# A change to a kernel

A Trainium2 kernel in Tile. Each change is traced through the code before it is run; then its result is given, and at the end why.

## The inputs

From the reference program:

~~~python
D_MODEL = 1024
BATCH = 1
SEQ = 512
DEPTH = 2
GRID_W = 64
CTX_LEN = 256
EPS = 1e-6
D_MIX = D_MODEL
D_FF = 4 * D_MODEL
N_MOD = 6
S5_WIDTH = D_MIX // 4
S5_GROUP = 16
S5_GROUPS = S5_WIDTH // S5_GROUP
S5_STATE = 64
GDN_HEAD = 64
GDN_HEADS = (D_MIX - S5_WIDTH) // (2 * GDN_HEAD)
GDN_WIDTH = GDN_HEADS * GDN_HEAD
GDN_CONV = 5
GDN_CHUNK = 64
RWKV_HEAD = 64
RWKV_WIDTH = D_MIX - S5_WIDTH - GDN_WIDTH
RWKV_HEADS = RWKV_WIDTH // RWKV_HEAD
DECAY_LORA = 64
ICLR_LORA = 64
GATE_LORA = 128
RWKV_GN_EPS = 64e-5
S5_COLS = S5_WIDTH
GDN_COLS = 4 * GDN_WIDTH + 4 * GDN_HEADS
RWKV_COLS = 3 * RWKV_WIDTH + 2 * DECAY_LORA + 2 * ICLR_LORA + GATE_LORA
IN_COLS = S5_COLS + GDN_COLS + RWKV_COLS
kernel_name = 'hybrid_s5_gdn_rwkv7_prefix_dit'
f32 = jnp.float32
_first_inputs = setup_inputs
_narrow_inputs = setup_inputs
~~~

The reference program's inputs, by name, type and shape:

~~~text
x: float32 [1, 512, 1024]
c: float32 [1, 1024]
ctx: float32 [1, 256, 1024]
c_ctx: float32 [1024]
mod_w: float32 [2, 1024, 6144]
mod_b: float32 [2, 6144]
norm_mix: float32 [2, 1024]
norm_mlp: float32 [2, 1024]
norm_final: float32 [1024]
w_in: float32 [2, 1024, 3352]
w_out: float32 [2, 1024, 1024]
s5_b_re: float32 [2, 16, 64, 16]
s5_b_im: float32 [2, 16, 64, 16]
s5_c_re: float32 [2, 16, 16, 64]
s5_c_im: float32 [2, 16, 16, 64]
s5_d: float32 [2, 256]
s5_a_re: float32 [2, 2, 16, 64]
s5_a_im: float32 [2, 2, 16, 64]
s5_log_dt: float32 [2, 2, 16]
s5_glu_w: float32 [2, 256, 256]
s5_glu_b: float32 [2, 256]
gdn_conv: float32 [2, 5, 1152]
gdn_a_log: float32 [2, 2, 6]
gdn_dt_bias: float32 [2, 2, 6]
gdn_norm: float32 [2, 64]
rwkv_mu: float32 [2, 1536]
rwkv_w0: float32 [2, 2, 384]
rwkv_w_up: float32 [2, 2, 64, 384]
rwkv_a0: float32 [2, 2, 384]
rwkv_a_up: float32 [2, 2, 64, 384]
rwkv_g_up: float32 [2, 128, 384]
rwkv_k_k: float32 [2, 384]
rwkv_k_a: float32 [2, 384]
rwkv_r_k: float32 [2, 6, 64]
rwkv_ln_w: float32 [2, 384]
rwkv_ln_b: float32 [2, 384]
mlp_w1: float32 [2, 1024, 4096]
mlp_w2: float32 [2, 4096, 1024]
~~~

## The kernel

This version passes the check below. Parts that the changes do not touch are left out, as marked.

~~~python
import math
from contextlib import ExitStack, contextmanager
import concourse.bass as bass
import concourse.tile as tile
from concourse import mybir
from concourse._compat import with_exitstack
F32 = mybir.dt.float32
F32R = mybir.dt.float32r
I32 = mybir.dt.int32
AF = mybir.ActivationFunctionType
OP = mybir.AluOpType
AX = mybir.AxisListType
P = 128
D = 1024
KT = 8
CT = 256
LT = 512
T = CT + LT
EPS = 1e-6
GN_EPS = 64e-5
DECAY = math.exp(-0.5)
TAGS = {"s": (516, 6), "g1": (256, 3), "r1": (128, 3), "carry": (128, 6), "gup": (128, 2),
        "td": (24, 4), "tp": (24, 4), "tq": (24, 4), "tg": (24, 4), "tr": (24, 4), "t5": (8, 6), "wc": (24, 4),
        "solve": (2048, 1)}
UNIT, UNITS, PAGES = 256, 8, 18
PLAIN, ROUND, OWN = range(3)
CHAIN, LEVEL, READ, PREP, S5, DENSE, FILL = range(7)
WHERE = (0, 0, 0, 0, 0, 3, 0, 0, 0, 0, 0, 0)
CONST = {}
_o = 0
for _n, _w in (("ident", 128), ("lt_f", 128), ("lt_b", 128), ("p_f", 128), ("p_b", 128),
               ("ones", 128), ("mr", 128), ("rm", 256), ("bo2", 2),
               ("sel2", 128), ("cent", 128), ("bo128", 128), ("scan", 512)):
    CONST[_n] = (_o, _w)
    _o += _w
CONST_W = _o
COLS = {}
_o = 0
for _n, _w in (("mod_b", 48), ("norm_mix", 8), ("norm_mlp", 8), ("mu", 12), ("w0", 6), ("a0", 6),
               ("k_k", 3), ("k_a", 3), ("r_k", 3), ("ln_w", 3), ("ln_b", 3), ("gnorm", 1),
               ("conv", 45), ("d", 2), ("glu_b", 2), ("are", 16), ("aim", 16), ("ldt", 16),
               ("dtb", 12), ("alog", 12), ("nfin", 8)):
    COLS[_n] = (_o, _w)
    _o += _w
COLS_W = _o
Y_ORDER = (0, 1, 2, 5, 3, 6, 4, 7)
HALVES = (slice(0, 64), slice(64, 128))
S5_W = 256 + 256 + 512 + 256 + 388
class Part:
    def __init__(self, tok, n, g):
        self.tok, self.n, self.g, self.nc, self.nt = tok, n, g, n // 64, n // 128
    def chunk(self, d, n):
        return self.nc - 1 - n if d else n
    def chunks(self, d, n0, n1):
        if d == 0:
            return slice(n0, n1)
        return slice(self.nc - 1 - n0, self.nc - n1 - 1 if n1 < self.nc else None, -1)
CTX, LAT = Part(0, CT, 1), Part(CT, LT, 0)
class Page:
    def __init__(self, t, kind, rank):
        self.t, self.kind, self.rank, self.owner = t, kind, [rank] * UNITS, [0] * UNITS
class Kern:
    def __init__(self, tc, ctx, a, out):
        self.tc, self.nc, self.ctx, self.a, self.out = tc, tc.nc, ctx, a, out
        nc = self.nc
        pool = lambda name, bufs, **k: ctx.enter_context(tc.tile_pool(name=name, bufs=bufs, **k))
        self.cp = pool("cp", 1)
        self.wp = pool("wp", 1)
        self.lp = pool("lp", 1)
        self.sp = pool("sp", 1)
        self.pp = pool("pp", 2, space=bass.MemoryType.PSUM)
        self.dr = pool("dr", 2, space=bass.MemoryType.DRAM)
        self.consts = self.cp.tile([P, CONST_W], F32, tag="consts", name="consts")
        nc.sync.dma_start(self.consts, a["consts"])
        for n, (o, w) in CONST.items():
            setattr(self, n, self.consts[:, o:o + w])
        self.mr3 = self.mr.rearrange("p (d i) -> p d i", d=2)
        self.rm3 = self.rm.rearrange("p (d i) -> p d i", d=2)
        self.mhalf = self.cp.tile([P, 12], F32, tag="mhalf", name="mhalf")
        nc.gpsimd.memset(self.mhalf, -0.5)
        self.uid = 0
        self.pages, self.scopes, self.now = [], [], 0.0
        self.rank = {}
        self.plain = PLAIN
        self.turn = 0
        self.more = iter(())
    @contextmanager
    def prio(self, c):
        tc = self.tc
        before = tc.cur_priority
        tc.cur_priority = self.rank.get(c, c * 1000000)
        yield
        self.rank[c] = tc.cur_priority
        tc.cur_priority = before
    def nm(self, s):
        self.uid += 1
        return f"{s}_{self.uid}"
    def tile(self, tag, w, p=P, dt=F32):
        full, bufs = TAGS[tag]
        t = self.sp.tile([P, full], dt, tag=tag, name=self.nm(tag), bufs=bufs)
        return t[:p, :w]
    def d(self, w):
        return self.tile("s", w)
    def new_page(self, kind, rank):
        t = self.sp.tile([P, UNIT * UNITS], (F32, F32R)[kind], tag="page", name=self.nm("page"), bufs=PAGES)
        with self.prio(CHAIN):
            one = t[:, 0:1]
            if kind == ROUND:
                self.nc.vector.tensor_copy(one, self.ident[:, 0:1])
            else:
                self.nc.gpsimd.memset(one, 0.0)
        self.pages.append(Page(t, kind, rank))
    def set_rounded(self, count):
        if not self.pages:
            for i in range(PAGES):
                self.new_page(ROUND if i < count else PLAIN, -1)
            return
        k = sum(p.kind == ROUND for p in self.pages)
        kind = PLAIN if k < count else ROUND
        free = sorted((p for p in self.pages if p.kind == kind and None not in p.rank), key=lambda p: max(p.rank))
        gone = free[:abs(k - count)]
        assert len(gone) == abs(k - count)
        for p in gone:
            self.pages.remove(p)
            self.new_page(1 - kind, max(max(p.rank), self.now + 0.5))
    def own(self, count, late, pieces):
        free = sorted((p for p in self.pages if p.kind == PLAIN and None not in p.rank), key=lambda p: max(p.rank))[:count]
        assert len(free) == count
        for p in free:
            p.kind = OWN
        more = True
        while more:
            self.plain = OWN
            with self.prio(S5):
                more = next(pieces, True) is None
            self.plain = PLAIN
            if more:
                yield
        for p in free:
            p.kind, p.rank = PLAIN, [self.now + late] * UNITS
    def s(self, w, p=P, keep=None, kind=None):
        if kind is None:
            kind = self.plain
        u = -(-w // UNIT)
        keep = self.scopes[-1] if keep is None else keep
        best = None
        for pg in self.pages:
            if pg.kind != kind:
                continue
            for o in range(0, UNITS - u + 1):
                r = pg.rank[o:o + u]
                if None in r:
                    continue
                near = slice(o // 4 * 4, (o + u + 3) // 4 * 4)
                others = [w for x, w in zip(pg.rank[near], pg.owner[near]) if x is None]
                cross = lambda w: (o + u - 1) // w - o // w - (u - 1) // w
                cost = (cross(4) + cross(2), math.floor(max(r)), sum(w != id(keep) for w in others), math.floor(max(r) * 5),
                        -len(others), o)
                if best is None or cost < best[0]:
                    best = (cost, pg, o)
        if best is None:
            raise MemoryError(f"arena: {u} units, " + " ".join("".join(".x"[x is None] for x in q.rank) for q in self.pages if q.kind == kind))
        _, pg, o = best
        pg.rank[o:o + u], pg.owner[o:o + u] = [None] * u, [id(keep)] * u
        keep.append((pg, o, u))
        return pg.t[:p, o * UNIT:o * UNIT + w]
    @contextmanager
    def scope(self):
        self.scopes.append([])
        yield
        self.release(self.scopes.pop())
    def release(self, kept):
        for pg, o, u in kept:
            pg.rank[o:o + u] = [self.now] * u
        kept.clear()
    def wide(self, tag, dt=F32):
        return self.wp.tile([P, 512], dt, tag=tag, name=self.nm(tag), bufs=3)
    def ps(self, tag, w=512):
        t = self.pp.tile([P, 512], F32, tag=tag, name=self.nm(tag), bufs=len(tag) == 1 and 2 or 1)
        return t[:, :w]
    def scratch(self, tag, shape, bufs=2):
        return self.dr.tile(shape, F32, tag=tag, name=self.nm("dr"), bufs=bufs)
    def load_layer(self, l):
        nc, a = self.nc, self.a
        cols = self.lp.tile([P, COLS_W], F32, tag="cols", name=self.nm("cols"), bufs=2)
        nc.sync.dma_start(cols, a["cols"][l])
        col = {n: cols[:, o:o + w] for n, (o, w) in COLS.items()}
        ncol = self.lp.tile([P, 96], F32, tag="ncol", name=self.nm("ncol"), bufs=2)
        o = [0]
        def derived(n, w, src, a, b):
            x = ncol[:, o[0]:o[0] + w]
            o[0] += w
            nc.vector.tensor_scalar(x, src, a, b, OP.mult, OP.add)
            col[n] = x
        derived("omu", 12, col["mu"], -1.0, 1.0)
        derived("hka", 3, col["k_a"], 0.5, 0.0)
        derived("omka", 3, col["k_a"], -0.5, 1.0)
        derived("hw0", 6, col["w0"], 0.5, 0.0)
        derived("ha0", 6, col["a0"], 0.5, 0.0)
        derived("hconv", 45, col["conv"], 0.5, 0.0)
        derived("hnorm", 1, col["gnorm"], 0.5, 0.0)
        derived("hglu", 2, col["glu_b"], 0.5, 0.0)
        nega = ncol[:, o[0]:o[0] + 12]
        nc.scalar.activation(nega, col["alog"], AF.Exp)
        nc.vector.tensor_scalar(nega, nega, -1.0, None, OP.mult)
        col["nega"] = nega
        mod = self.lp.tile([P, 48, 2], F32, tag="mod", name=self.nm("mod"), bufs=2)
        return col, mod
    def weight(self, src, eng):
        nc = self.nc
        self.turn += 1
        low = {"p": nc.gpsimd, "v": nc.vector}[eng[self.turn % len(eng)]]
        st, hi, lo = [x[:, :src.shape[-1]] for x in (self.wide("wl"), self.wide("wh", F32R), self.wide("wo", F32R))]
        nc.sync.dma_start(st, src)
        nc.scalar.copy(hi, st)
        low.tensor_tensor(lo, st, hi.bitcast(F32), OP.subtract)
        return hi, lo
    def rows(self, src, eng):
        hi, lo = [x.rearrange("p (k n) -> p k n", k=4) for x in self.weight(src.rearrange("p k n -> p (k n)"), eng)]
        return [(hi[:, k], lo[:, k]) for k in range(4)]
    def split(self, dst, src):
        nc = self.nc
        hi, lo = dst
        nc.scalar.copy(hi, src)
        nc.vector.tensor_tensor(lo, src, hi.bitcast(F32), OP.subtract)
    def new_act(self, n, keep=None):
        return [self.s(n, keep=keep, kind=ROUND) for _ in range(2)]
    def product(self, ps, w, acts, first=True, last=True, fresh=False):
        nc = self.nc
        terms = [[(hi, ah), (lo, ah), (hi, al)] for (hi, lo), (ah, al) in zip(w, acts)]
        order = sum(terms, []) if not fresh else sum([t[:2] for t in terms], []) + [t[2] for t in terms]
        for i, (x, y) in enumerate(order):
            nc.tensor.matmul(ps, x, y, start=(first and i == 0), stop=(last and i == len(order) - 1))
    def dense(self, src, acts, n, eng, fresh=False):
        ps = self.ps("d", n)
        for k in (0, 4):
            self.product(ps, self.rows(src[:, k:k + 4], eng), acts[k:k + 4], k == 0, k == 4, fresh)
        return ps
    def rows_rstd(self, ps, n, scale, eps, tag):
        nc = self.nc
        v = self.tile(tag, n)
        nc.vector.tensor_scalar(v, ps, scale, eps, OP.mult, OP.add)
        r = self.tile(tag, n)
        nc.gpsimd.tensor_tensor(r, v, self.mhalf[:, :n], OP.pow)
        return r
    def bcast(self, r, w, sel, nt, tag, rt):
        nc = self.nc
        pt = self.ps(tag, nt * 128)
        for i in range(nt):
            nc.tensor.transpose(pt[:w, i * 128:(i + 1) * 128], r[:, i * w:(i + 1) * w], self.ident)
        nc.scalar.copy(rt[:w], pt[:w])
        ps = self.ps(tag, nt * 128)
        nc.tensor.matmul(ps, sel, rt[:w], start=True, stop=True)
        return ps
    def head_rstd(self, sq, nt, scale, eps, tag, small):
        nc = self.nc
        ps = self.ps(tag, 2 * nt)
        for t in range(nt):
            nc.tensor.matmul(ps[:, 2 * t:2 * t + 2], sq[:, t * 128:(t + 1) * 128], self.bo2, start=True, stop=True)
        r = self.rows_rstd(ps, 2 * nt, scale, eps, small)
        return self.bcast(r, 2, self.sel2[:2], nt, tag, self.s(nt * 128, 2))
    def solve(self, probs, nc_):
# ... lines 263 to 267 left out
        def blocks(dram, store):
            dr = dram.rearrange("(j h k x) a b -> j h k a x b", j=len(probs), h=2, k=2)
            for j, (blk, _) in enumerate(probs):
                for h in range(2):
                    for k in range(2):
                        p0 = 64 * h + 32 * k
                        sb = blk(h)[p0:p0 + 32].rearrange("p n d i -> p (n d) i")[:, :, k * 32:k * 32 + 32]
                        nc.sync.dma_start(*((dr[j, h, k], sb) if store else (sb, dr[j, h, k])))
        dn = new("dn")
        blocks(dn, True)
        w = self.tile("solve", 2048)
# ... lines 279 to 326 left out
    def gdn_gates(self, bgs, part, col):
        nc = self.nc
        nt, q = part.nt, 6 * part.nc
        ps = self.ps("d", 24 * nt)
# ... lines 331 to 333 left out
        gt = self.lp.tile([P, 288], F32, tag="gates", name=self.nm("gates"), bufs=2)
# ... lines 335 to 368 left out
        src = pq[:, 3 * q:].rearrange("p (f d c) -> p f d c", f=3, d=2)
# ... lines 370 to 372 left out
    def conv(self, ps, i, n, col):
        nc = self.nc
        cp = self.d(n + 4)
# ... lines 376 to 385 left out
        return acc
    def transposed(self, src, nt, tag):
        p = self.ps(tag, nt * 128)
        for t in range(nt):
            self.nc.tensor.transpose(p[:, t * 128:(t + 1) * 128], src[:, t * 128:(t + 1) * 128], self.ident)
        return p
    def by_head(self, p, nt, flip, keep):
        nc = self.nc
        o = self.s(nt * 128, keep=keep).rearrange("p (c v) -> p c v", v=64)
        for h in range(2):
            for r, rs in enumerate(HALVES):
                nc.scalar.copy(o[HALVES[1 - h if flip else h], r::2], p[rs].rearrange("p (t h v) -> p t h v", t=nt, h=2)[:, :, h])
        return o
# ... lines 399 to 418 left out
    def rwkv_shared(self, x, i, n):
        nc = self.nc
        if i == 1:
            return x
        t = self.d(n)
        nc.scalar.activation(t, x, AF.Tanh, scale=(1.0, None, 0.5)[i])
        if i == 2:
            nc.vector.tensor_scalar(t, t, 0.5, 0.5, OP.mult, OP.add)
        return t
    def cmul(self, eng, o, x, y, t, conj=False):
        tt = eng.tensor_tensor
        (orr, oi), (xr, xi), (yr, yi), (t0, t1) = o, x, y, t
        tt(t0, xr, yr, OP.mult)
        tt(t1, xi, yi, OP.mult)
        tt(orr, t0, t1, OP.add if conj else OP.subtract)
        tt(t0, xi, yr, OP.mult)
        tt(t1, xr, yi, OP.mult)
        tt(oi, t0, t1, OP.subtract if conj else OP.add)
    def s5_tables(self, l, col, tags):
        nc, v = self.nc, self.nc.vector
        tk = self.scratch("tk", [8, P, S5_W])
        rho_k = self.lp.tile([P, 16], F32, tag="rho", name=self.nm("rho"), bufs=2)
        self.s5k[l] = tk, rho_k
        kept, turn = [], [0]
        def bank(w=512):
            turn[0] ^= 1
            return self.ps(tags[turn[0]], w)
# ... lines 446 to 450 left out
        def new(k=1):
            n[0] += k
            return w[:, n[0] - 1] if k == 1 else w[:, n[0] - k:n[0]]
        stt, ts, tt = v.scalar_tensor_tensor, v.tensor_scalar, v.tensor_tensor
        sc5 = self.s(80)
        sc = [sc5[:, 16 * i:16 * i + 16] for i in range(5)]
        BIG = 12582912.0
        def rnd(o, x, f):
            ts(o, x, f, BIG, OP.mult, OP.add)
            ts(o, o, BIG, None, OP.subtract)
# ... lines 461 to 500 left out
        def double(s, cm):
            s2, c2 = new(), new()
            stt(s2, cm, 1.0, s, OP.add, OP.mult)
            ts(s2, s2, 2.0, None, OP.mult)
            stt(c2, s, -2.0, s, OP.mult, OP.mult)
            return s2, c2
# ... lines 507 to 547 left out
        for i, src in enumerate((pr, pi)):
# ... lines 549 to 568 left out
        for d in range(2):
# ... lines 570 to 579 left out
            while p < 96:
# ... lines 581 to 585 left out
                if p < 96:
                    nr, ni = self.tile('t5', 8), self.tile('t5', 8)
                    self.cmul(v, (nr, ni), (ur, ui), (ur, ui), (self.tile('t5', 8), self.tile('t5', 8)))
# ... lines 589 to 634 left out
    def s5_mixer(self, l):
# ... lines 636 to 638 left out
        parts = (CTX, LAT)
        col = self.par[l][0]
        src = [[self.pd[l, p][j] for p in parts] for j in range(2)]
# ... lines 642 to 645 left out
        def load(hh):
            x = self.s(T)
            for part, s in zip(parts, src[hh]):
                nc.sync.dma_start(x[:, part.tok:part.tok + part.n], s)
            return x
        for hh in range(2):
# ... lines 652 to 671 left out
            for gg in range(4):
# ... lines 673 to 690 left out
                for d in range(2):
# ... lines 692 to 699 left out
                    tt(a2, a2, b2, OP.subtract)
                    rho = rho_k[:, 8 * d + gp:8 * d + gp + 1].to_broadcast([P, 96])
                    for c, x in enumerate((a, a2)):
                        e = 96 * d
# ... lines 704 to 716 left out
                for g2, rs in enumerate(HALVES):
                    py = self.ps("d", 96)
                    nc.tensor.matmul(py, ml[:, g2], u[:, gg * 2 + g2], start=True, stop=False)
                    for d in range(2):
                        nc.tensor.matmul(py, pr[rs, d], ro[0][rs, d], start=False, stop=False)
                        nc.tensor.matmul(py, pi[rs, d], ro[1][rs, d], start=False, stop=(d == 1))
                    nc.scalar.copy(yg[:, gg * 2 + g2], py)
                self.release(work)
                yield
            z = self.s(T, keep=kept)
            with self.scope():
                x = load(hh)
                yt = [self.s(512, 96).rearrange("p (j g c) -> p j g c", g=8, j=4) for _ in range(2)]
                for g0 in (0, 4):
                    ps = self.ps("d")
                    for g in range(4):
                        nc.tensor.transpose(ps[:96, g * 128:(g + 1) * 128], yg[:, g0 + g], self.ident)
                    sv = ps[:96].rearrange("p (g j c) -> p j g c", g=4, j=8)
                    for i in range(2):
                        nc.scalar.copy(yt[i][:, :, g0:g0 + 4], sv[:, 4 * i:4 * i + 4])
                yield
                for i in range(2):
                    ps = self.ps("d", 384).rearrange("p (j n) -> p j n", j=4)
                    for j in range(4):
                        nc.tensor.transpose(ps[:, j], yt[i][:, j].rearrange("p g c -> p (g c)"), self.ident[:96, :96])
                    v.scalar_tensor_tensor(z.rearrange("p (n j) -> p j n", j=8)[:, 4 * i:4 * i + 4],
                                           x.rearrange("p (n j) -> p j n", j=8)[:, 4 * i:4 * i + 4],
# ... lines 744 to 747 left out
                nc.gpsimd.tensor_tensor(w, w, z, OP.mult)
                nc.scalar.activation(w, w, AF.Tanh, scale=math.sqrt(2.0 / math.pi))
                nc.gpsimd.tensor_scalar(w, w, 0.5, 0.5, OP.mult, OP.add)
                tt(z, z, w, OP.mult)
                zs.append(z)
            self.release(yk)
            yield
        with self.scope():
            gluw = self.s(512).rearrange("p (k n) -> p k n", k=2)
            nc.sync.dma_start(gluw, self.a["gluw"][l])
            for hh in range(2):
                o = self.s(T)
                for part in parts:
                    c = slice(part.tok, part.tok + part.n)
                    ps = self.ps("d", part.n)
                    for kk in range(2):
                        nc.tensor.matmul(ps, gluw[:, kk, hh * 128:(hh + 1) * 128], zs[kk][:, c], start=(kk == 0), stop=(kk == 1))
                    nc.scalar.activation(o[:, c], ps, AF.Tanh, scale=0.5, bias=col["hglu"][:, hh:hh + 1])
                v.scalar_tensor_tensor(o, o, 1.0, zs[hh], OP.add, OP.mult)
                nc.gpsimd.tensor_scalar(o, o, 0.5, None, OP.mult)
                for part, dst in zip(parts, y[hh]):
                    if dst is not None:
                        nc.sync.dma_start(dst, o[:, part.tok:part.tok + part.n])
        self.release(kept)
    def silu_c(self):
        nc = self.nc
        c = self.d(2 * KT).rearrange("p (k c) -> p k c", k=KT)
        sg = self.cp.tile([P, KT, 2], F32, tag="sc", name="sc")
        nc.sync.dma_start(c, self.a["cT"])
        nc.vector.tensor_scalar(c, c, 0.5, None, OP.mult)
        nc.scalar.activation(sg, c, AF.Tanh)
        nc.vector.scalar_tensor_tensor(sg, sg, 1.0, c, OP.add, OP.mult)
        parts = self.cp.tile([P, KT, 4], F32R, tag="scp", name="scp")
        self.split((parts[:, :, 0:2], parts[:, :, 2:4]), sg)
        self.sc, self.scp = sg, parts
    def mods(self, l, groups, eng):
        nc = self.nc
        col, mod = self.par[l]
        for g in groups:
            ps = self.ps("d")
            for k in range(KT):
                if k % 4 == 0:
                    next(self.more, None)
                src = self.a["mod_w"][l, g][:, k]
                if eng is None:
                    with self.scope():
                        st = self.s(512)
                        nc.sync.dma_start(st, src)
                        nc.tensor.matmul(ps[:2], self.sc[:, k], st, start=(k == 0), stop=(k == KT - 1))
                    continue
                hi, lo = self.weight(src, eng)
                nc.tensor.matmul(ps[:4], self.scp[:, k], hi, start=(k == 0), stop=False)
                nc.tensor.matmul(ps[:2], self.scp[:, k, 0:2], lo, start=False, stop=(k == KT - 1))
            row = self.d(512)
            r = 2 if eng is None else 4
            nc.scalar.copy(row[:r], ps[:r])
            pt = self.ps("d", 4 * r).rearrange("p (j c) -> p j c", j=4)
            for j in range(4):
                nc.tensor.transpose(pt[:, j], row[:r, j * 128:(j + 1) * 128], self.ident[:r, :r])
            m = mod[:, 4 * g:4 * g + 4]
            nc.vector.tensor_tensor(m, pt[:, :, 0:2], col["mod_b"][:, 4 * g:4 * g + 4].unsqueeze(2).to_broadcast([P, 4, 2]), OP.add)
            if eng is not None:
                nc.vector.tensor_tensor(m, m, pt[:, :, 2:4], OP.add)
    def rstd(self, x, part):
        nc = self.nc
        n, nt = part.n, part.nt
        acc = None
        for k in range(KT):
            sq = self.d(n)
            nc.scalar.activation(sq, x[k], AF.Square)
            if acc is None:
                acc = sq
            else:
                nc.vector.tensor_tensor(acc, acc, sq, OP.add)
        ps = self.ps("d", 2 * nt)
        for t in range(nt):
            nc.tensor.matmul(ps[:, 2 * t:2 * t + 2], acc[:, t * 128:(t + 1) * 128], self.bo2, start=True, stop=True)
        v = self.tile("td", nt)
        nc.vector.tensor_reduce(v, ps.rearrange("p (t h) -> p t h", h=2), AX.X, OP.add)
        r = self.rows_rstd(v, nt, 1.0 / D, EPS, "td")
        return self.bcast(r, 1, self.ones[0:1], nt, "d", self.d(n))
    def norm(self, x, part, gain, mod=None, sh=0, rs=None):
        nc, n = self.nc, part.n
        if rs is None:
            rs = self.rstd(x, part)
        if mod is not None:
            ab = self.lp.tile([P, KT, 2], F32, tag="ab", name=self.nm("ab"), bufs=2)
            nc.vector.scalar_tensor_tensor(ab, mod[:, sh + 8:sh + 16], 1.0, gain.unsqueeze(2).to_broadcast([P, KT, 2]),
                                           OP.add, OP.mult)
            gain = ab[:, :, part.g]
        for k in range(KT):
            h = self.d(n)
            nc.vector.scalar_tensor_tensor(h, x[k], gain[:, k:k + 1], rs, OP.mult, OP.mult)
            yield h
    def act_norm(self, x, part, gain, mod, sh, rs=None):
        nc, acts = self.nc, []
        for k, h in enumerate(self.norm(x, part, gain, mod, sh, rs)):
            hi, lo = self.new_act(part.n)
            shift = mod[:, sh + k, part.g:part.g + 1]
            nc.scalar.activation(hi, h, AF.Identity, bias=shift)
            nc.vector.scalar_tensor_tensor(lo, h, shift, hi.bitcast(F32), OP.add, OP.subtract)
            acts.append((hi, lo))
        return acts
    def load_x(self, src, part, kept):
        with self.prio(DENSE):
            x = [self.s(part.n, keep=kept) for _ in range(KT)]
            for k, t in enumerate(x):
                self.nc.sync.dma_start(t, src(k))
        return x
    def front(self, l, parts, eng, late=None):
        nc, a = self.nc, self.a
        col, mod = self.par[l]
        with self.prio(DENSE), self.scope():
            acts = []
            for part, x, kept, *rs in parts:
                acts.append(self.act_norm(x, part, col["norm_mix"], mod, 0, *rs))
                self.release(kept)
                self.pd[l, part] = {}
            parts = [p[0] for p in parts]
            full = l == 0 or LAT in parts
            def project(j):
                next(self.more, None)
                ps = [self.ps("d", part.n) for part in parts]
                for k in (0, 4):
                    w = self.rows(a["w_in"][l, j][:, k:k + 4], eng)
                    for p, act in zip(ps, acts):
                        self.product(p, w, act[k:k + 4], k == 0, k == 4)
                return zip(parts, ps)
            def store(part, j, t):
                name = "".join(str(i) for i in j) if isinstance(j, tuple) else j
                d = self.pd[l, part][j] = self.scratch(f"p{name}{'cl'[part is LAT]}", [P, part.n])
                nc.sync.dma_start(d, t)
            def s5():
                for j in range(2):
                    for part, ps in project(j):
                        t = self.d(part.n)
                        nc.scalar.copy(t, ps)
                        store(part, j, t)
                if late is not None:
                    self.more = self.own(5, late, self.s5_mixer(l))
            def gdn(i, f):
                for part, ps in project(2 + 4 * f + i):
                    if i == 3:
                        t = self.d(part.n)
                        nc.scalar.activation(t, ps, AF.Tanh, scale=0.5)
                        nc.vector.scalar_tensor_tensor(t, t, 1.0, ps, OP.add, OP.mult)
                    else:
                        t = self.conv(ps, 3 * i + f, part.n, col)
                    store(part, 2 + 4 * f + i, t)
            def rwkv(i, f):
                for part, ps in project(17 + 3 * f + i):
                    store(part, 17 + 3 * f + i, self.shift_mix(ps, 3 * i + f, part, col))
            def shared(i):
                x = []
                for part, ps in project(14 + i):
                    x.append(self.rwkv_shared(self.shift_mix(ps, 9 + i, part, col), i, part.n))
                    if i == 2:
                        store(part, 16, x[-1])
                return x
# ... lines 907 to 947 left out
    def out_proj(self, l, part, x, halves):
        for _ in self.more:
            pass
        nc, a, n, g = self.nc, self.a, part.n, part.g
        eng = 'p' if part is LAT else 'v'
        with self.prio(DENSE), self.scope():
            acts = []
            for k in [Y_ORDER[4 * h + i] for h in halves for i in range(4)]:
                b = self.outs.get((l, part, k))
                if b is None:
                    t = self.d(n)
                    nc.sync.dma_start(t, self.yd[l, part][k])
                    b = self.new_act(n)
                    self.split(b, t)
                acts.append(b)
            for j in range(KT):
                ps = self.ps("d", n)
                for i, h in enumerate(halves):
                    self.product(ps, self.rows(a["w_out"][l, j][:, 4 * h:4 * h + 4], eng), acts[4 * i:4 * i + 4],
                                 i == 0, h == halves[-1])
                nc.vector.scalar_tensor_tensor(x[j], ps, self.par[l][1][:, 16 + j, g:g + 1], x[j], OP.mult, OP.add)
    def deliver(self, l, part, k, t):
        if self.at_once is None:
            self.nc.sync.dma_start(self.yd[l, part][k], t)
        else:
            b = self.outs[l, part, k] = self.new_act(part.n, self.at_once)
            self.split(b, t)
    def back(self, l, part, x, between=lambda: None):
        nc, a, n, g = self.nc, self.a, part.n, part.g
        col, mod = self.par[l]
        eng = 'p' if part is LAT else 'v'
        with self.prio(DENSE):
            self.now += 0.01
            between()
            with self.scope():
                acts = self.act_norm(x, part, col["norm_mlp"], mod, 24)
                for fb in range(8):
                    self.now += 0.01
                    with self.scope():
                        us = []
                        for ft in range(4):
                            ps = self.dense(a["w1"][l, fb * 4 + ft], acts, n, eng)
                            r = self.d(n)
                            nc.scalar.activation(r, ps, AF.Relu)
                            nc.vector.tensor_tensor(r, r, r, OP.mult)
                            b = self.new_act(n)
                            self.split(b, r)
                            us.append(b)
                        for jp in range(4):
                            for jj in range(2):
                                j = jp * 2 + jj
                                ps = self.ps("d", n)
                                self.product(ps, self.rows(a["w2"][l, fb, jp][:, 4 * jj:4 * jj + 4], eng), us)
                                nc.vector.scalar_tensor_tensor(x[j], ps, mod[:, 40 + j, g:g + 1], x[j], OP.mult, OP.add)
    def jobs(self, l, part, before):
        self.yd[l, part] = [self.scratch(f"y{k}{'cl'[part is LAT]}", [P, part.n]) for k in range(KT)]
        emit = l == 0 or part is LAT
        return [[cls(self, l, f, part, emit, before[f][i] if before else None)
                 for i, cls in enumerate((GdnJob, RwkvJob))] for f in range(3)]
    def run(self):
        nc, a = self.nc, self.a
        self.pd, self.yd, self.gd, self.s5k, self.outs = {}, {}, {}, {}, {}
        self.at_once = None
        xin = lambda part: lambda k: a["xin"][k][:, part.tok:part.tok + part.n]
        self.silu_c()
        self.set_rounded(6)
        self.par = [self.load_layer(l) for l in range(2)]
        pairs = []
        for l in range(2):
            for part in (CTX, LAT):
                pairs += self.jobs(l, part, pairs[-3:] if part is LAT else None)
        kc, kl, ky = [], [], []
        xc, xl = self.load_x(xin(CTX), CTX, kc), self.load_x(xin(LAT), LAT, kl)
        with self.prio(DENSE):
            rs = []
            for x, part, kept in ((xc, CTX, kc), (xl, LAT, kl)):
                rs.append(self.s(part.n, keep=kept))
                nc.scalar.copy(rs[-1], self.rstd(x, part))
            self.mods(0, (0, 2, 1, 3), None)
        self.now = 1.5
        with self.prio(FILL):
            for _ in self.s5_tables(0, self.par[0][0], ('gc', 'rc')):
                pass
        self.now = 3
        self.front(0, ((CTX, xc, kc, rs[0]), (LAT, xl, kl, rs[1])), 'vp')
        xd = [self.scratch(f"xd{k}", [P, LT], 1) for k in range(KT)]
        def mods(l, *groups):
            with self.prio(DENSE):
                self.mods(l, groups, 'v')
        self.now = 0
        def start():
            self.set_rounded(0)
            self.more = self.own(5, 5, self.s5_mixer(0))
            mods(0, *range(4, 4 + 6))
        def context():
            self.set_rounded(4)
            mods(1, 0, 2, 1, 3)
            xc[:] = self.load_x(xin(CTX), CTX, kc)
            self.out_proj(0, CTX, xc, (0, 1))
            self.back(0, CTX, xc, lambda: mods(0, *range(4 + 6, 12)))
        def latents():
            self.set_rounded(6)
            xl[:] = self.load_x(xin(LAT), LAT, kl)
            self.out_proj(0, LAT, xl, (0, 1))
            self.back(0, LAT, xl, lambda: self.front(1, ((CTX, xc, kc),), 'v'))
            with self.prio(DENSE):
                for k in range(KT):
                    nc.sync.dma_start(xd[k], xl[k])
        def tables():
            with self.prio(S5):
                for _ in self.s5_tables(1, self.par[1][0], "pq"):
                    pass
        def latents1():
            self.set_rounded(4)
            self.front(1, ((LAT, xl, kl),), 'ppv', 2.6)
            mods(1, *range(4, 12))
        def freed():
            self.set_rounded(0)
        def part1():
            self.set_rounded(3)
            xl[:] = self.load_x(lambda k: xd[k], LAT, kl)
            self.out_proj(1, LAT, xl, (0,))
        def last():
            self.at_once = ky
        hooks = {}
        for i, late, f in ((-1, 0, start), (2, 7, context), (5, 5, latents), (6, 0.5, tables),
                           (7, 2, latents1), (8, 0, freed), (10, 2, part1), (10, 0, last)):
            hooks.setdefault(i, []).append((late, f))
        self.run_jobs(pairs, hooks)
        self.set_rounded(8)
# ... lines 1078 to 1084 left out
    def run_jobs(self, pairs, hooks):
        def step(c, dt, f):
            at = self.now
            self.now = at + dt
            with self.prio(c), self.scope():
                f()
            self.now = at
            for _ in range(1):
                next(self.more, None)
        def prepare(pair, at):
            step(PREP, at, pair[0].prep)
            step(PREP, at + 0.3, pair[1].prep)
            step(PREP, at + 0.5, lambda: self.solve([j.problem() for j in pair], pair[0].part.nc))
            step(PREP, at + 0.5, pair[1].prep2)
# ... lines 1099 to 1121 left out
class Job:
    def __init__(self, K, l, f, part, emit, prev):
        self.K, self.l, self.f, self.part, self.emit, self.prev = K, l, f, part, emit, prev
        self.till_post, self.till_chain, self.till_end = [], [], []
        self.state = None
        self.col = K.par[l][0]
    def source(self, j, keep=None):
        K = self.K
        t = K.s(self.part.n, keep=keep)
        K.nc.sync.dma_start(t, K.pd[self.l, self.part][j])
        return t
    def park(self, name, t):
        w = t.shape[-1]
        dram = self.K.scratch(f"{name}{w}", [P, w], 3)
        self.K.nc.sync.dma_start(dram, t)
        return dram
    def fetch(self, dram, keep):
        w = dram.shape[-1]
        t = self.K.s(w, keep=keep)
        self.K.nc.sync.dma_start(t, dram)
        return t
    def gather(self, ot, po, n):
        nc, part = self.K.nc, self.part
        for d in range(2):
            lo = min(part.chunk(d, n), part.chunk(d, n - 1)) * 64
            o = ot[:, lo:lo + 128]
            if n >= part.nc // 2:
                nc.vector.tensor_tensor(o, o, po[:, d], OP.add)
            else:
                nc.scalar.copy(o, po[:, d])
class GdnJob(Job):
    def normed(self, j, scale, keep=None):
# ... lines 1154 to 1159 left out
        ss = K.tile("tp", m)
# ... lines 1161 to 1170 left out
        per = lambda x: x.rearrange("p (c d i) -> p c d i", d=2, i=64)
# ... lines 1172 to 1223 left out
    def problem(self):
        return lambda h: self.nt, self.ytt
# ... lines 1226 to 1229 left out
        wide = lambda keep: K.s(128 * C, keep=keep).rearrange("p (n d v) -> p n d v", d=2, v=64)
# ... lines 1231 to 1265 left out
    def chain(self):
# ... lines 1267 to 1270 left out
        new = lambda: K.tile("g1", 256).rearrange("p (h d v) -> p h d v", h=2, d=2)
# ... lines 1272 to 1281 left out
        for n in range(C):
# ... lines 1283 to 1288 left out
            if n < C - 1 or part is CTX:
# ... lines 1290 to 1292 left out
                else:
                    self.state = K.tile("carry", 128).rearrange("p (d v) -> p d v", d=2)
# ... lines 1295 to 1322 left out
        ps = K.head_rstd(sq, part.nt, 1.0 / 64, EPS, "gc", "tg")
# ... lines 1324 to 1327 left out
class RwkvJob(Job):
    def prep(self):
        K, f, part, emit, col = self.K, self.f, self.part, self.emit, self.col
# ... lines 1331 to 1336 left out
        self.wc = K.tile("wc", 2 * C)
# ... lines 1338 to 1348 left out
        sg, ic = [[self.source((i, d, f), early) for d in range(2)] for i in range(2)]
# ... lines 1350 to 1376 left out
        ps = K.transposed(v, nt, "p")
# ... lines 1378 to 1420 left out
    def prep2(self):
        K, part, bk = self.K, self.part, self.bk
        nc, n, C = K.nc, part.n, part.nc
        self.kb = []
        for d in range(2):
            with K.scope():
                kb = K.s(2 * n)
                for n0 in range(0, C, 4):
                    ps = K.transposed(bk[d][:, n0:n0 + 4].rearrange("p n a i -> p (n a i)"), 4, "p")
                    nc.scalar.copy(kb[:, 128 * n0:128 * n0 + 512], ps)
                self.kb.append(self.park(f"kb{d}", kb))
            K.release(self.till_b[d])
    def problem(self):
        return lambda h: self.A, self.ytt
# ... lines 1435 to 1463 left out
        self.kb = [fetch(t, "p (n h i) -> p n h i") for t in self.kb]
        self.R = [fetch(t, "p (h n i) -> p h n i") for t in self.R]
        K.release(self.till_post)
    def chain(self):
# ... lines 1468 to 1472 left out
        new = lambda tag: view(K.tile(tag, 128))
# ... lines 1474 to 1476 left out
        else:
            st = self.prev.state
        bank = K.ps("rc")
        p1, p3 = [view(bank[:, 128 * i:128 * i + 128]) for i in range(2)]
        po = view(bank[:, 256:])
        for n in range(C):
            for d in range(2):
                for hs in HALVES:
                    nc.tensor.matmul(p1[hs, d], kr[d][hs, n, 0], st[hs, d], start=True, stop=True)
            for h, hs in enumerate(HALVES):
                nc.vector.tensor_tensor(xv[h][hs, n], xv[h][hs, n], p1[hs], OP.add)
# ... lines 1488 to 1491 left out
            else:
                ns = None
            if ns is not None:
                wc = self.wc3[:, :, n]
                nc.gpsimd.tensor_tensor(ns, st, wc.unsqueeze(2).to_broadcast([P, 2, 64]), OP.mult)
                for d in range(2):
                    for h, hs in enumerate(HALVES):
# ... lines 1499 to 1501 left out
            if emit:
                with K.prio(READ):
                    i = n % 2
                    for d in range(2):
                        for h, hs in enumerate(HALVES):
                            j = i if d == 0 else 1 - i
                            o = po[hs, d, j * 64:j * 64 + 64]
                            nc.tensor.matmul(o, st[hs, d], kr[d][hs, n, 1], start=True, stop=False)
                            nc.tensor.matmul(o, xv[h][:, n, d], self.R[d][:, h, n], start=False, stop=True)
                    if i == 1:
                        self.gather(self.yt, po, n)
            st = ns
        K.release(self.till_chain)
    def readout(self):
        if not self.emit:
            return
        K, f, yt, part, col = self.K, self.f, self.yt, self.part, self.col
# ... lines 1519 to 1521 left out
        gup = K.tile("gup", 128)
        nc.sync.dma_start(gup, K.a["gup"][self.l][:, f * 128:(f + 1) * 128])
        yc, sq = K.s(n), K.s(n)
        ps = K.ps("rc", n)
        nc.tensor.matmul(ps, K.cent, yt, start=True, stop=True)
        nc.vector.tensor_copy(yc, ps)
        nc.scalar.activation(sq, ps, AF.Square)
        ps = K.head_rstd(sq, part.nt, 1.0 / 64, GN_EPS, "rc", "tr")
        nc.vector.tensor_tensor(yc, yc, ps, OP.mult)
        nc.vector.tensor_scalar(yc, yc, col["ln_w"][:, fc], col["ln_b"][:, fc], OP.mult, OP.add)
        nc.gpsimd.tensor_tensor(yc, yc, bonus, OP.add)
        ps = K.ps("rc", n)
        nc.tensor.matmul(ps, gup, gdn, start=True, stop=True)
        nc.vector.tensor_tensor(yc, yc, ps, OP.mult)
        K.deliver(self.l, part, 5 + f, yc)
        K.release(self.till_end)
@with_exitstack
def hybrid_kernel(ctx: ExitStack, tc: tile.TileContext, a, out):
    Kern(tc, ctx, a, out).run()
def host_consts(np):
    c = np.zeros((P, CONST_W), np.float32)
    def put(n, v):
        o, w = CONST[n]
        c[:v.shape[0], o:o + w] = v.reshape(v.shape[0], w)
    i = np.arange(P)
    same = (i[:, None] // 64) == (i[None, :] // 64)
    f = lambda m: np.asarray(m, np.float32)
    put("ident", np.eye(P, dtype=np.float32))
    put("lt_f", f((i[:, None] > i[None, :]) & same))
    put("lt_b", f((i[:, None] < i[None, :]) & same))
    put("p_f", f((i[:, None] <= i[None, :]) & same))
    put("p_b", f((i[:, None] >= i[None, :]) & same))
    put("ones", np.ones((P, P), np.float32))
    j = np.arange(64)
    le = (i[:, None] % 64) <= j[None, :]
    ge = (i[:, None] % 64) >= j[None, :]
    put("mr", f(np.concatenate([le, ge], 1)))
    lt = (i[:, None] % 64) < j[None, :]
    gt = (i[:, None] % 64) > j[None, :]
    put("rm", f(np.concatenate([lt, le, gt, ge], 1)))
    put("bo2", f((i[:, None] // 64) == np.arange(2)[None, :]))
    put("sel2", f(np.arange(2)[:, None] == (i[None, :] // 64)))
    put("cent", f(np.eye(P)) - f((i[:, None] // 64) == (i[None, :] // 64)) / np.float32(64))
    put("bo128", f((i[:, None] // 64) == (i[None, :] // 64)))
    put("scan", f((np.arange(LT)[None, :] % 64 != 0) & (i[:, None] >= 0)))
    return c
def host_cols(np, x, l):
    c = np.zeros((P, COLS_W), np.float32)
    def put(n, v):
        o, w = COLS[n]
        c[:, o:o + w] = np.asarray(v).reshape(P, w)
    fm = lambda v: np.asarray(v).reshape(-1, P).T
    put("mod_b", fm(x["mod_b"][l]))
    put("norm_mix", fm(x["norm_mix"][l]))
    put("norm_mlp", fm(x["norm_mlp"][l]))
    put("nfin", fm(x["norm_final"]))
    mu = fm(x["rwkv_mu"][l])
    put("mu", mu)
    put("w0", fm(x["rwkv_w0"][l].reshape(-1)))
    put("a0", fm(x["rwkv_a0"][l].reshape(-1)))
    for n in ("k_k", "k_a", "ln_w", "ln_b"):
        put(n, fm(x["rwkv_" + n][l]))
    put("r_k", fm(x["rwkv_r_k"][l].reshape(-1)))
    put("gnorm", np.concatenate([x["gdn_norm"][l]] * 2))
    put("conv", np.transpose(np.asarray(x["gdn_conv"][l]).reshape(5, 9, P), (2, 1, 0)))
    put("d", fm(x["s5_d"][l]))
    put("glu_b", fm(x["s5_glu_b"][l]))
    st = lambda v: np.transpose(np.asarray(v).reshape(2, 8, P), (2, 0, 1))
    put("are", st(x["s5_a_re"][l]))
    put("aim", st(x["s5_a_im"][l]))
    put("ldt", st(np.repeat(np.asarray(x["s5_log_dt"][l]), 64, axis=1)))
    put("dtb", np.broadcast_to(np.asarray(x["gdn_dt_bias"][l]).reshape(1, 12), (P, 12)))
    put("alog", np.broadcast_to(np.asarray(x["gdn_a_log"][l]).reshape(1, 12), (P, 12)))
    return c
def host_ups(np, x, l):
    return np.stack([np.concatenate([np.asarray(x[n][l])] * 2, axis=1) for n in ("rwkv_w_up", "rwkv_a_up")])
def host_s5bc(np, x, l):
    b = lambda v: np.transpose(np.asarray(v).reshape(8, 128, 16), (1, 0, 2)).reshape(P, 128)
    o = np.zeros((P, 768), np.float32)
    o[:, 0:128] = b(x["s5_b_re"][l])
    o[:, 128:256] = b(x["s5_b_im"][l])
    for i, n in enumerate(("s5_c_re", "s5_c_im")):
        v = np.transpose(np.transpose(np.asarray(x[n][l]), (0, 2, 1)).reshape(8, 128, 16), (1, 0, 2))
        o[:, 256 + 256 * i:512 + 256 * i].reshape(P, 8, 32)[:, :, 0:16] = v
    return o
def host_gluw(np, x, l):
    return np.transpose(np.asarray(x["s5_glu_w"][l]).reshape(2, P, 256), (1, 0, 2))
def host_blocks(np, w):
    n = w.shape[1]
    return np.transpose(w.reshape(8, P, n // P, P), (2, 1, 0, 3))
def host_mod_w(np, w):
    return np.transpose(w.reshape(8, P, 12, 512), (2, 1, 0, 3))
def host_w_in(np, w):
    s5, q, k, v, z, bg = 0, 256, 640, 1024, 1408, 1792
    r, rk, rv, dn = 1816, 2200, 2584, 2968
    parts = [w[:, s5:256]]
    for f in range(3):
        parts += [w[:, o + f * P:o + f * P + P] for o in (q, k, v, z)]
    parts.append(w[:, dn:dn + 384])
    for f in range(3):
        parts += [w[:, o + f * P:o + f * P + P] for o in (r, rk, rv)]
    parts += [w[:, bg:bg + 24], np.zeros((D, P - 24), np.float32)]
    return host_blocks(np, np.concatenate(parts, axis=1))
def host_w2(np, w):
    v = w.reshape(8, 4, P, 4, 2, P)
    return np.transpose(v, (0, 3, 2, 4, 1, 5)).reshape(8, 4, P, 8, P)
def host_arrays(np, x):
# ... lines 1629 to 1631 left out
    return {
        "xin": np.concatenate([fm(x["ctx"][0]), fm(x["x"][0])], axis=2),
        "cT": np.stack([x["c"][0].reshape(8, P).T, x["c_ctx"].reshape(8, P).T], axis=2),
        "consts": host_consts(np),
# ... lines 1636 to 1639 left out
        "gluw": np.stack([host_gluw(np, x, l) for l in ls]),
        "mod_w": np.stack([host_mod_w(np, x["mod_w"][l]) for l in ls]),
        "w_in": np.stack([host_w_in(np, x["w_in"][l]) for l in ls]),
        "w_out": np.stack([host_blocks(np, x["w_out"][l])[:, :, Y_ORDER] for l in ls]),
# ... lines 1644 to 1646 left out
def kernel(**inputs):
# ... lines 1648 to 1652 left out
    for name, v in host_arrays(np, inputs).items():
        v = np.ascontiguousarray(v)
        arrays[f"in_{name}_dram"] = v
        aps[name] = nc.dram_tensor(f"in_{name}_dram", v.shape, mybir.dt.from_np(v.dtype), kind="ExternalInput").ap()
    out = nc.dram_tensor("out_0_dram", (8, P, LT), F32, kind="ExternalOutput").ap()
# ... lines 1658 to 1663 left out
~~~

## The check

Each version is built for the chip and then run in the instruction-level simulator with its race detector on. The run must end, and the outputs must be finite and agree with the reference within bounds. A version can fail by a data race, a semaphore race, a deadlock, NaN or inf, wrong values, a read of memory that it has not written, or a refusal by the build. The simulator fills memory that was never written with NaN and refuses most reads of bytes that still belong to an earlier tile. Tile gives a tile its slot at its first write; tiles of one tag take their slots in the order in which the code first writes them, while other ready work may be reordered; a deadlock over slots is found when the kernel is built. The race detector takes semaphore waits and drains, with what follows from them, as order. Queue order serves between TensorE's matmuls and transposes, except in the row-tile case below; on another engine it does not order a compute instruction's write after an earlier compute instruction's read, whatever the distance. It also counts as data races, when nothing orders them, two engines on one PSUM bank and 32-partition quadrant, reads included; two matmuls from different row tiles of one tiling mode into one bank and quadrant; and two Pool instructions in which different Q7 cores both read or both write the same 16 partitions, the cores being counted from each operand's start partition. A wait on an engine's compute instruction covers its earlier compute instructions. Most reads of SBUF or PSUM bytes last written under another tensor's name are refused, padding included.

## Change 1, to the kernel above

~~~diff
--- before.py
+++ after.py
@@ -29,8 +29,8 @@
 CONST = {}
 _o = 0
 for _n, _w in (("ident", 128), ("lt_f", 128), ("lt_b", 128), ("p_f", 128), ("p_b", 128),
-               ("ones", 128), ("mr", 128), ("rm", 256), ("bo2", 2),
-               ("sel2", 128), ("cent", 128), ("bo128", 128), ("scan", 512)):
+               ("ones", 128), ("rm", 256), ("bo2", 2),
+               ("sel2", 128), ("cent", 128), ("bo128", 128), ("scan", 512), ("sum4", 2)):
     CONST[_n] = (_o, _w)
     _o += _w
 CONST_W = _o
@@ -74,8 +74,8 @@
         nc.sync.dma_start(self.consts, a["consts"])
         for n, (o, w) in CONST.items():
             setattr(self, n, self.consts[:, o:o + w])
-        self.mr3 = self.mr.rearrange("p (d i) -> p d i", d=2)
         self.rm3 = self.rm.rearrange("p (d i) -> p d i", d=2)
+        self.mr3 = self.rm3[:, :, 64:]
         self.mhalf = self.cp.tile([P, 12], F32, tag="mhalf", name="mhalf")
         nc.gpsimd.memset(self.mhalf, -0.5)
         self.uid = 0
@@ -174,7 +174,7 @@
             pg.rank[o:o + u] = [self.now] * u
         kept.clear()
     def wide(self, tag, dt=F32):
-        return self.wp.tile([P, 512], dt, tag=tag, name=self.nm(tag), bufs=3)
+        return self.wp.tile([P, 512], dt, tag=tag, name=self.nm(tag), bufs={"wl": 4, "wh": 3, "wo": 2}[tag])
     def ps(self, tag, w=512):
         t = self.pp.tile([P, 512], F32, tag=tag, name=self.nm(tag), bufs=len(tag) == 1 and 2 or 1)
         return t[:, :w]
@@ -772,42 +772,35 @@
     def silu_c(self):
         nc = self.nc
         c = self.d(2 * KT).rearrange("p (k c) -> p k c", k=KT)
-        sg = self.cp.tile([P, KT, 2], F32, tag="sc", name="sc")
+        sg = self.cp.tile([P, KT, 32], F32, tag="sc", name="sc")
+        nc.gpsimd.memset(sg, 0.0)
         nc.sync.dma_start(c, self.a["cT"])
         nc.vector.tensor_scalar(c, c, 0.5, None, OP.mult)
-        nc.scalar.activation(sg, c, AF.Tanh)
-        nc.vector.scalar_tensor_tensor(sg, sg, 1.0, c, OP.add, OP.mult)
-        parts = self.cp.tile([P, KT, 4], F32R, tag="scp", name="scp")
-        self.split((parts[:, :, 0:2], parts[:, :, 2:4]), sg)
-        self.sc, self.scp = sg, parts
-    def mods(self, l, groups, eng):
+        nc.scalar.activation(sg[:, :, 0:2], c, AF.Tanh)
+        nc.vector.scalar_tensor_tensor(sg[:, :, 0:2], sg[:, :, 0:2], 1.0, c, OP.add, OP.mult)
+        self.sc = sg
+    def mods(self, l, groups, arena=False):
         nc = self.nc
         col, mod = self.par[l]
         for g in groups:
             ps = self.ps("d")
-            for k in range(KT):
-                if k % 4 == 0:
-                    next(self.more, None)
-                src = self.a["mod_w"][l, g][:, k]
-                if eng is None:
-                    with self.scope():
-                        st = self.s(512)
-                        nc.sync.dma_start(st, src)
-                        nc.tensor.matmul(ps[:2], self.sc[:, k], st, start=(k == 0), stop=(k == KT - 1))
-                    continue
-                hi, lo = self.weight(src, eng)
-                nc.tensor.matmul(ps[:4], self.scp[:, k], hi, start=(k == 0), stop=False)
-                nc.tensor.matmul(ps[:2], self.scp[:, k, 0:2], lo, start=False, stop=(k == KT - 1))
+            for k0 in (0, 4):
+                next(self.more, None)
+                with self.scope():
+                    st = []
+                    for k in range(k0, k0 + 4):
+                        t = self.s(512) if arena else self.wide("wl")
+                        nc.sync.dma_start(t, self.a["mod_w"][l, g][:, k])
+                        st.append(t)
+                    for i, t in enumerate(st):
+                        nc.tensor.matmul(ps[32 * i:32 * i + 32], self.sc[:, k0 + i], t, start=(k0 == 0), stop=(k0 == 4))
             row = self.d(512)
-            r = 2 if eng is None else 4
-            nc.scalar.copy(row[:r], ps[:r])
-            pt = self.ps("d", 4 * r).rearrange("p (j c) -> p j c", j=4)
+            nc.scalar.copy(row, ps)
+            pt = self.ps("d", 8).rearrange("p (j c) -> p j c", j=4)
             for j in range(4):
-                nc.tensor.transpose(pt[:, j], row[:r, j * 128:(j + 1) * 128], self.ident[:r, :r])
+                nc.tensor.matmul(pt[:, j], row[:, j * 128:(j + 1) * 128], self.sum4, start=True, stop=True)
             m = mod[:, 4 * g:4 * g + 4]
-            nc.vector.tensor_tensor(m, pt[:, :, 0:2], col["mod_b"][:, 4 * g:4 * g + 4].unsqueeze(2).to_broadcast([P, 4, 2]), OP.add)
-            if eng is not None:
-                nc.vector.tensor_tensor(m, m, pt[:, :, 2:4], OP.add)
+            nc.vector.tensor_tensor(m, pt, col["mod_b"][:, 4 * g:4 * g + 4].unsqueeze(2).to_broadcast([P, 4, 2]), OP.add)
     def rstd(self, x, part):
         nc = self.nc
         n, nt = part.n, part.nt
@@ -1023,7 +1016,7 @@
             for x, part, kept in ((xc, CTX, kc), (xl, LAT, kl)):
                 rs.append(self.s(part.n, keep=kept))
                 nc.scalar.copy(rs[-1], self.rstd(x, part))
-            self.mods(0, (0, 2, 1, 3), None)
+            self.mods(0, (0, 2, 1, 3), True)
         self.now = 1.5
         with self.prio(FILL):
             for _ in self.s5_tables(0, self.par[0][0], ('gc', 'rc')):
@@ -1033,7 +1026,7 @@
         xd = [self.scratch(f"xd{k}", [P, LT], 1) for k in range(KT)]
         def mods(l, *groups):
             with self.prio(DENSE):
-                self.mods(l, groups, 'v')
+                self.mods(l, groups)
         self.now = 0
         def start():
             self.set_rounded(0)
@@ -1555,7 +1548,6 @@
     j = np.arange(64)
     le = (i[:, None] % 64) <= j[None, :]
     ge = (i[:, None] % 64) >= j[None, :]
-    put("mr", f(np.concatenate([le, ge], 1)))
     lt = (i[:, None] % 64) < j[None, :]
     gt = (i[:, None] % 64) > j[None, :]
     put("rm", f(np.concatenate([lt, le, gt, ge], 1)))
@@ -1563,6 +1555,7 @@
     put("sel2", f(np.arange(2)[:, None] == (i[None, :] // 64)))
     put("cent", f(np.eye(P)) - f((i[:, None] // 64) == (i[None, :] // 64)) / np.float32(64))
     put("bo128", f((i[:, None] // 64) == (i[None, :] // 64)))
+    put("sum4", f((i[:, None] % 32) == np.arange(2)[None, :]))
     put("scan", f((np.arange(LT)[None, :] % 64 != 0) & (i[:, None] >= 0)))
     return c
 def host_cols(np, x, l):
~~~

### Trace

1. Hunks in diff order:
   - CONST drops `mr` (128 columns) and adds `sum4` (2 columns) at the end.
   - `mr3` becomes a view of `rm3`.
   - `wide` gets bufs `wl` 4, `wh` 3, `wo` 2 in place of 3 each.
   - `silu_c` makes `sg` [128, 8, 32], zeroes it, writes columns 0:2, and drops `scp`.
   - `mods` issues four 32-column matmuls into the four quadrants of one `d` bank, then sums the quadrants with `sum4`.
   - Both call sites change arguments, and the host drops `put("mr")` and adds `put("sum4")`.

2. Is `mr3` the same mask? The host writes `rm` as `[lt, le, gt, ge]`, 64 columns each. `rm3` splits it as d=2, i=128, so d=0 holds lt, le and d=1 holds gt, ge. `self.rm3[:, :, 64:]` is therefore le and ge, shape [128, 2, 64], exactly the old `mr` contents. Its row step is 128 instead of 64; the code that consumes it is in left-out lines. A 3-D strided view is a legal engine operand, and the values agree.

3. Does every constant reach its offset? `setattr` runs over CONST, and host `put` uses the same dictionary. `sum4` is [128, 2] with 1 where `i % 32 == c`. It is loaded by the single DMA of `consts`. Width was 2050 and is now 2050 - 128 + 2 = 1924; `scan` and the others move on both sides together.

4. Does SBUF still fit? Per partition, padded to 32 bytes:
   - cp: consts 7712, mhalf 64, sc 1024, giving 8800.
   - wp: 9 slots × 2048 = 18432, unchanged, as 4+3+2 = 3+3+3.
   - sp: `s` 12480, `g1` 3072, `r1` 1536, `carry` 3072, `gup` 1024, five small tags 1920, `t5` 192, `wc` 384, `solve` 8192, pages 18 × 8192 = 147456; total 179328.
   - lp: cols 1920, ncol 768, mod 768, ab 128, gates 2304, rho 128; total 6016.

   The sum is 212576. The Trainium skill's SBUF page puts about 208 KiB (212992) as usable after the descriptor scratch. That leaves 416 bytes. The old total was 212256, so growth is 320 bytes: 832 for sc less scp, minus 512 from consts. The printed tiles fit. A further persistent tile in left-out lines could not be counted, so a small risk stays.

5. Is `sg` fully written before the matmul reads it? `nc.gpsimd.memset(sg, 0.0)` covers all 8 × 32 columns. The Tanh then writes `sg[:, :, 0:2]`, and the in-place `scalar_tensor_tensor` uses [128, 8, 2] against `c` [128, 8, 2]. Pool, ACT and DVE touch one tile, so Tile derives the waits. Columns 2..31 stay 0, so no NaN enters.

6. Matmul operands: `self.sc[:, k0 + i]` is [128, 32] F32 stationary, `t` is [128, 512] F32 moving, output [32, 512] F32, one bank of 2 KiB. K=128, M=32, N=512. Output starts at partitions 0, 32, 64, 96. Is 96 allowed? The Trainium skill's TensorE page lists 0/32/64/96 as tile starts and says the output start picks the column tile. The mixed F32 and F32R pairing of the old code is gone, so dtypes agree.

7. Do the four open groups disturb each other? Trip k0=0: i=0..3 start at quadrants 0..3, each with start true. k0=4: the same four quadrants with start false, stop true. The Trainium skill's PSUM page says clearing is per bank × quadrant written, and that groups in different quadrants of one bank are independent. So quadrant i gets `sc[i]·W[i] + sc[4+i]·W[4+i]`. All four use the same full row span, so no two row tiles meet in a bank and quadrant. ACT reads only after Tile's wait on the last matmul.

8. Is the sum right? `nc.scalar.copy(row, ps)` fills 128 × 512, all written by step 7. For j, lhsT is `row[:, 128j:128j+128]`, rhs `sum4`, out `pt[:, j]` [128, 2]. Entry (m, c) is the sum over i of row 32i+c, column 128j+m: all eight k terms for condition c. Each is a single start/stop matmul; later starts clear bits in that bank, not data, and no earlier column accumulates again. The final add uses [128, 4, 2] against the broadcast `mod_b`. The old second add of `pt[:, :, 2:4]` is not needed, because the full F32 product carries both halves.

9. Can `wl` slots deadlock? Without arena, four tiles `t` are written before their four matmuls. Slots are 4, so all four DMAs proceed once earlier users release. At k0=4 the first new tile waits for the i=0 matmul of k0=0, already ahead of it. With the old 3 slots the fourth write would block; with 4 it does not. `weight` holds one `wl` at a time. For `wo` with 2 slots, `rows` results are consumed by `product` before the next `rows` call in `dense`, `project`, `out_proj` and `back`, so one is live and one ahead.

10. Can PSUM tag `d` (2 slots) deadlock? `next(self.more, None)` runs at k0=0 before `ps` is written, and at k0=4 while it holds one slot. The S5 step there uses `py` and similar one at a time, so the other slot serves. The old code made the same calls at k=0 and k=4, so scope nesting gets the same count too. `pt` then takes the other slot while `ps` is released after the copy.

11. Arena path: four `self.s(512)` take 2 units each, 8 units. PLAIN pages are 12 × 8 = 96 units; x takes 8 + 16, rs takes 3, so 27 are held and 8 more fit. The mods scope opens after `next` and closes before the following one, so a generator scope left open stays below it.

12. Remaining references: `self.mr`, `scp` or another `wide` tag in left-out lines cannot be seen; no printed line uses them. The riskiest access is the matmul into `ps[96:128]`, closed by the tile-start rule and the per-quadrant bits. Second is the 416-byte space margin, positive on the printed lines. The forecast is a pass.

Verdict before the run: it passes the check (chance of passing: 82 in 100).

### Result

The version passed the check. It also gave the right result on a Trainium2 chip.

## Why change 1 passed

A near version was refused by the build:

~~~text
ValueError: Not enough space for pool "sp" with 175.125 kb per partition, max_allocated=0 in MemoryType.SB. There was 166.875 kb per partition left
  Pool allocated at kernel.py:66
  line 1653, in kernel: hybrid_kernel(tc, aps, out)
~~~

From that version to this one:

~~~diff
--- before.py
+++ after.py
@@ -30,5 +30,5 @@
 _o = 0
 for _n, _w in (("ident", 128), ("lt_f", 128), ("lt_b", 128), ("p_f", 128), ("p_b", 128),
-               ("ones", 128), ("mr", 128), ("rm", 256), ("bo2", 2),
+               ("ones", 128), ("rm", 256), ("bo2", 2),
                ("sel2", 128), ("cent", 128), ("bo128", 128), ("scan", 512), ("sum4", 2)):
     CONST[_n] = (_o, _w)
@@ -75,6 +75,6 @@
         for n, (o, w) in CONST.items():
             setattr(self, n, self.consts[:, o:o + w])
-        self.mr3 = self.mr.rearrange("p (d i) -> p d i", d=2)
         self.rm3 = self.rm.rearrange("p (d i) -> p d i", d=2)
+        self.mr3 = self.rm3[:, :, 64:]
         self.mhalf = self.cp.tile([P, 12], F32, tag="mhalf", name="mhalf")
         nc.gpsimd.memset(self.mhalf, -0.5)
@@ -175,5 +175,5 @@
         kept.clear()
     def wide(self, tag, dt=F32):
-        return self.wp.tile([P, 512], dt, tag=tag, name=self.nm(tag), bufs=4 if tag == "wm" else 3)
+        return self.wp.tile([P, 512], dt, tag=tag, name=self.nm(tag), bufs={"wl": 4, "wh": 3, "wo": 2}[tag])
     def ps(self, tag, w=512):
         t = self.pp.tile([P, 512], F32, tag=tag, name=self.nm(tag), bufs=len(tag) == 1 and 2 or 1)
@@ -790,5 +790,5 @@
                     st = []
                     for k in range(k0, k0 + 4):
-                        t = self.s(512) if arena else self.wide("wm")
+                        t = self.s(512) if arena else self.wide("wl")
                         nc.sync.dma_start(t, self.a["mod_w"][l, g][:, k])
                         st.append(t)
@@ -1549,5 +1549,4 @@
     le = (i[:, None] % 64) <= j[None, :]
     ge = (i[:, None] % 64) >= j[None, :]
-    put("mr", f(np.concatenate([le, ge], 1)))
     lt = (i[:, None] % 64) < j[None, :]
     gt = (i[:, None] % 64) > j[None, :]
~~~

The place nearest to breaking is SBUF space. The code decides the sizes and the message gives the limit: all pools must fit one partition.

The near version needed 175.125 kb for `sp` (179328 bytes, matching the printed tags) and had 166.875 kb left, so it was 8.25 kb short. There a fourth tag, `wm`, held four 2 KiB slots beside three each of `wl`, `wh` and `wo`, thirteen in all.

This version stages the mod weights in `self.wide("wl")` with `bufs={"wl": 4, "wh": 3, "wo": 2}[tag]`, nine slots, which returns 8 kb. That alone stays 0.25 kb short. Dropping `("mr", 128)` returns another 512 bytes, giving 175.375 kb, 0.25 kb more than `sp` needs. `self.mr3 = self.rm3[:, :, 64:]` keeps the mask, because `rm` is `[lt, le, gt, ge]` and the slice is le and ge.

Four `wl` slots match the four tiles written before their matmuls. The four accumulation groups share a bank but lie in different quadrants, which the Trainium skill's PSUM page states are independent. `memset(sg, 0.0)` fills the 30 unused columns, so `sum4` sums defined rows.

The trace in hindsight. The forecast was right. Step 4 decided it: its `sp` total of 179328 bytes equals the message's 175.125 kb, and its growth of 320 bytes recounts. Its "That leaves 416 bytes", repeated in step 12, is false: the near message plus the 8704 bytes returned leaves 256. The 160 bytes between are not explained by printed lines.

Step 10's "`py` and similar one at a time" and step 12's absence of other users rest partly on left-out lines. The pass settles the doubt about space and the quadrant outputs, the latter on a chip too. Step 6's "mixed F32 and F32R pairing of the old code" is false: the old code paired F32 with F32 (`self.sc` with `st`) and F32R with F32R (`self.scp` with `hi` and `lo`), never one with the other. What three `wl` slots would do, raised in step 9, is not run; the first tile's matmul does not need the fourth tile, so by the check's rules the fourth write may only have to wait for it.

To carry over. When a change adds staging buffers to a nearly full SBUF, add every pool in bytes, slots times padded size, and check that a reused tag still has as many slots as tiles held together.
